# A change to a kernel

A Trainium2 kernel in raw Bass. Each change is traced through the code before it is run; then its result is given, and at the end why.

## The inputs

From the reference program:

~~~python
D_MODEL = 1024
BATCH = 1
SEQ = 256
DEPTH = 2
GRID_W = 64
CTX_LEN = 256
N_EVEN = (DEPTH + 1) // 2
N_ODD = DEPTH // 2
HEAD_DIM = 64
ATTN_HEADS = (D_MODEL // 2) // HEAD_DIM
ATTN_KV_HEADS = ATTN_HEADS // 4
ATTN_GROUP = ATTN_HEADS // ATTN_KV_HEADS
WINDOW = 128
ATTN_BLOCK = 128
ROPE_BASE = 10000.0
HGRN_EXPAND = 128
HGRN_WIDTH = D_MODEL // 2
HGRN_HEADS = HGRN_WIDTH // HGRN_EXPAND
HGRN_DK = HGRN_EXPAND
HGRN_DV = HGRN_EXPAND
CHUNK = 64
RET_HEADS = 4
RET_DK = D_MODEL // RET_HEADS
RET_DV = 2 * RET_DK
RET_BASE = 10000.0
FFN_HIDDEN = -(-8 * D_MODEL // (3 * 256)) * 256
A_Q = ATTN_HEADS * HEAD_DIM
A_KV = ATTN_KV_HEADS * HEAD_DIM
EVEN_PARTS = (('a_q', A_Q), ('a_k', A_KV), ('a_v', A_KV), ('b_q', HGRN_WIDTH), ('b_ff', HGRN_WIDTH),
              ('b_fb', HGRN_WIDTH), ('b_i', HGRN_WIDTH), ('b_g', HGRN_WIDTH))
EVEN_IN = A_Q + 2 * A_KV + 5 * HGRN_WIDTH
EVEN_OUT = A_Q + HGRN_HEADS * HGRN_DV
ODD_OUT = RET_HEADS * RET_DV
EPS = 1e-6
DN_HEADS = 8
def setup_inputs(seed=0):
    out = dict(first_inputs(seed))
    for name, value in second_inputs(seed + 1).items():
        if name != "x":
            out[name + "_2"] = value
    return out
def setup_inputs(seed=0):
    import zlib
    import numpy as np
    out = dict(_drawn_inputs(seed))
    spreads = {}
    factors = {'norm_g': 4.031,
     'attn_qk_norm_g': 8.0,
     'attn_sink': 8.0,
     'hgrn_out_norm_g': 8.0,
     'hgrn_lb': 8.0,
     'norm_mix_2': 4.818,
     'dn_norm_2': 7.643,
     'swa_q_norm_2': 8.0,
     'swa_k_norm_2': 8.0,
     'swa_sinks_2': 3.885,
     'norm_ffn_2': 3.041,
     'ffn_conv_b_2': 5.245}
    for name, (base, spread) in spreads.items():
        noise = np.random.default_rng([zlib.crc32(name.encode()), seed]).standard_normal(out[name].shape)
        drawn = base * np.exp(spread * noise) if base else spread * noise
        out[name] = jnp.asarray(drawn.astype(out[name].dtype))
    for name, factor in factors.items():
        out[name] = (out[name] * factor).astype(out[name].dtype)
    return out
~~~

## The kernel

This version passes the check below. Parts that the changes do not touch are left out, as marked.

~~~python
from contextlib import ExitStack
import numpy as np
import concourse.bass as bass
from concourse import mybir
F32 = mybir.dt.float32
I32 = mybir.dt.int32
U8 = mybir.dt.uint8
ALU = mybir.AluOpType
ACT = mybir.ActivationFunctionType
AXX = mybir.AxisListType.X
P = 128
D = 1024
KD = D // P
# ... lines 14 to 20 left out
EVEN_HEADS, HD = 8, 64
HG = 4
# ... lines 23 to 82 left out
class Plan:
# ... lines 84 to 89 left out
        self.who, self.bank, self.before, self.last = "", [], [], {}
# ... lines 91 to 108 left out
    def free_jobs(self, stage, n, engine="A"):
# ... lines 110 to 112 left out
    def weights(self, stage, jobs_per_tile, engine="A"):
# ... lines 114 to 118 left out
    def ring_used(self, kind, n, halves):
        which = ("tile", self.tiles // 2 % RING) if halves == 2 else ("half", self.tiles % (2 * RING))
# ... lines 121 to 148 left out
    def pairs(self, stage, groups, after=None):
# ... lines 150 to 159 left out
                self.free_jobs(f"{after}{p - 1}", 1)
        if after:
            self.free_jobs(f"{after}3", 1)
MOD_GROUPS = [(layer, g) for layer in range(4) for g in range(3)]
MOD_SUM_AFTER = {"even": (13,), "odd": (8, 15, 24, 38)}
MOD_EARLY = 8
MOD_UP_SUM, MOD_DOWN_SUM = {8: 3, 18: 4}, {3: 5, 7: 6, 11: 7}
MOD_ODD = (12, 5, 5, 6)
def up_slabs(q):
    return 1 if q != 8 and q < 21 else 0
DOWN_SLABS = (2, 2, 2, 2, 2, 2, 2, 2, 3, 3, 2, 0)
# ... lines 171 to 179 stand in the diff
    a = Plan()
    a.slab_tiles("modA", 2)
    a.free_jobs("xT", KD)
    a.slab_tiles("modA2", 2)
    a.free_jobs("norm0", 1)
    def tiles(where, stages, engine="A"):
        job = 0
        for name, jobs in stages:
            a.start(name)
            for n in jobs:
                for left in range(n, 0, -1):
# ... lines 191 to 200 left out
    for slot in range(SLOTS):
# ... lines 202 to 204 left out
        for j, k in fill_at(slot):
            if (j, k) == (0, 0):
                a.start(f"head{slot // PER_ROUND}")
            if k == 0:
                a.add(f"head{slot // PER_ROUND}", "A")
# ... lines 210 to 214 left out
        if slot in PARTS:
# ... lines 216 to 236 left out
    for l in range(2):
# ... lines 238 to 245 left out
        a.add(f"dn_z@{l}", "A")
        a.add(f"dn_z@{l}", "A")
        a.add(f"dn_cum@{l}", "V")
        a.tile_used()
        a.add(f"dn_z@{l}", "A")
        a.add(f"dn_z@{l}", "A")
# ... lines 252 to 273 left out
    def link(self, ins):
        self.n += 1
        ins.then_inc(self.sem, 1)
        self.eng.wait_ge(self.sem, self.n)
# ... lines 278 to 283 left out
def first_then_second_block(nc, a, out):
    pl = make_plan()
    DEPTH2 = a["w_in_2"].shape[0]
    with ExitStack() as ctx:
# ... lines 288 to 301 left out
        mod_w = sb("mod_w", [P, 2, 2048])
# ... lines 303 to 305 left out
        st = sb("st", [P, 512])
# ... lines 307 to 325 left out
        mx = ctx.enter_context(nc.psum_tensor("mx", [P, 4, 512], F32))
# ... lines 327 to 341 left out
        cat = view(10240, 4, 1024)
        x_tok = cat
# ... lines 344 to 418 left out
        mod_used, mod_red, mod_sb, mod_t, mod_c = sem("mod_slabs_used"), sem("mod_summed"), sem("mod_rows_sb"), sem("mod_cols_ps"), sem("mod_cols_sb")
# ... lines 420 to 425 left out
        st_p1, st_p6, st_p7, st_p2, st_x, st_z = (sem(f"st_{n}") for n in (
            "product1", "product6", "product7", "product2", "x_full", "z_full"))
# ... lines 428 to 439 left out
        norm_h, h_ready = sem("norm_scaled"), sem("h_ready")
        merged = sem("merged")
        qk_ss, qk_rs, qk_ready = sem("qk_ss"), sem("qk_rs"), sem("qk_ready")
        att_s, att_m, att_p, att_t, att_pt, att_o, att_d = (sem(f"att_{n}") for n in (
# ... lines 444 to 467 left out
        def _(sp):
# ... lines 469 to 472 left out
            def load_slabs(t):
                while slab.n < len(pl.slab_tile):
# ... lines 475 to 479 left out
                    if i >= 2:
                        sp.wait_ge(mod_used, i - 1)
# ... lines 482 to 509 left out
            for h in range(HG):
# ... lines 511 to 547 left out
            def small_weights(l):
                if l:
                    sp.wait_ge(acc_full, pl.own[f"swa_v@{l - 1}"][-1] + 1)
                else:
                    sp.wait_ge(mod_used, KD * (len(MOD_GROUPS) - 1))
# ... lines 553 to 583 left out
        def _(pe):
# ... lines 585 to 600 left out
            def product(out, w, h, start, stop, ready=lambda k: None, more=False):
                n = w.shape[1]
                for k in range(n):
                    ready(k)
                    ins = nc.tensor.matmul(out, w[:, k, :], h[:, k, :], start=start and k == 0, stop=stop and k == n - 1,
                                           skip_group_check=more)
                return ins
            def emptied(n, who="AV"):
                if "A" in who:
                    need(pe, acc_a, pl.emptied("A", n))
# ... lines 611 to 621 left out
            def first_use(k):
                if fresh[0] is not None:
                    pe.wait_ge(h_ready, KD * fresh[0] + k + 1)
# ... lines 625 to 658 left out
            def down(src, groups, width, ready, after=lambda p: None):
                for p in range(4):
                    banks = [bank() for _ in range(PAIR)]
                    at = 0
                    for g, n in enumerate(groups):
                        w = weights(256, n)
                        for f, b in enumerate(banks):
# ... lines 666 to 676 left out
            def transposed(src, tiles, blocks=1, first=0, last=KD):
                for k in range(first * blocks, last * blocks, blocks):
                    b = bank()
                    for q in range(blocks):
                        for j, i in enumerate(tiles):
# ... lines 682 to 703 left out
            def mod_sum():
                g = summed.next() + 1
                pe.wait_ge(mod_used, KD * g)
                pe.wait_ge(mod_sb, g)
                if g > 3:
                    pe.wait_ge(mod_c, g)
                for j in range(mod_conds(g)):
                    for c in range(4):
                        ins = nc.tensor.matmul(mx[32 * c:32 * c + 32, 3, :], mod_sel[:, j, :],
                                               mod_acc(g, j)[:, 512 * c:512 * c + 512],
                                               start=j == 0, stop=j == mod_conds(g) - 1, tile_position=(0, 32 * c))
                ins.then_inc(mod_red, 1)
            def mod_after(where):
                if where:
# ... lines 718 to 720 left out
                    if job_ in MOD_SUM_AFTER.get(where, ()):
                        mod_sum()
# ... lines 723 to 725 left out
            def norm(use, width, name):
                stage(name)
                b = bank()
                pe.wait_ge(norm_add, 6 * use + 6)
                nc.tensor.matmul(b[:, 0:width], ones, n_sum[:, 0:width], start=True, stop=False)
                pe.wait_ge(norm_sq, KD * use + KD)
                nc.tensor.matmul(b[:, 0:width], ones, n_sq[1][:, 0:width], start=False, stop=True).then_inc(acc_full, 1)
                if use:
                    spare(mx[:, 1, :], 3 if width == 512 else 2)
                fresh[0] = use
            def attention(base, units, fill):
                n = len(units)
                for u in range(n + 3):
# ... lines 739 to 743 left out
                    if 2 <= u <= n + 1:
                        o, blocks = u - 2, units[u - 2][2]
                        pe.wait_ge(att_p, base + o + 1)
# ... lines 747 to 750 left out
                    if u >= 3:
                        o, (_, _, blocks, v) = u - 3, units[u - 3]
                        pe.wait_ge(att_pt, base + o + 1)
                        since(pe, att_d, base, o)
                        for j in range(blocks):
                            ins = nc.tensor.matmul(mx[:, 3, HD * (o % 8):HD * (o % 8 + 1)],
                                                   att_PT[o % 2][:, P * j:P * (j + 1)], v[j],
                                                   start=j == 0, stop=j == blocks - 1)
                        ins.then_inc(att_o, 1)
# ... lines 760 to 784 left out
                    ins = nc.tensor.transpose(b[:, P * j:P * (j + 1)], qk_p[i][:, P * j:P * (j + 1)], ident)
                ins.then_inc(acc_full, 1)
                b = bank()
                nc.tensor.transpose(b[:, 0:P], qk_p[i][:, 512:640], ident).then_inc(acc_full, 1)
            done("even_qkT", 2 * NT)
            units = []
            att_S, att_PT = eS, ePT
            for i in BOTH:
                for kv in range(2):
                    for j in range(4):
                        half = slice(HD * kv, HD * kv + HD)
# ... lines 796 to 802 stand in the diff
                need(pe, hg_st, w)
                kd = e_set[d][3]
                for t in range(NT):
                    ins = nc.tensor.transpose(acc[:, 2, P * t:P * (t + 1)], kd[:, P * t:P * (t + 1)], ident)
                ins.then_inc(hg_kt, 1)
            def scores(h, d):
                need(pe, hg_st, 2 * h + d)
                for t in range(NT):
                    s = slice(P * t, P * (t + 1))
                    for early in (True, False):
                        at = 32 * (early == (d == 1))
# ... lines 814 to 817 left out
            def updates(h, d):
# ... lines 819 to 821 left out
                for c in range(8):
                    half = slice(64 * (c % 2), 64 * (c % 2) + 64)
                    ins = nc.tensor.matmul(acc[:, 2 + c % 2, P * (c // 2):P * (c // 2 + 1)], h_kd[half, d, c // 2, :],
                                           hv[half, c // 2, P * h:P * (h + 1)], start=True, stop=True)
                ins.then_inc(hg_u, 1)
            def outputs(h):
# ... lines 828 to 831 left out
                for t in range(NT):
# ... lines 833 to 835 left out
                    for c in (2 * t, 2 * t + 1):
                        half = slice(64 * (c % 2), 64 * (c % 2) + 64)
                        for dd, first in ((0, c == 0), (1, c == 3)):
                            if not first:
                                ins = nc.tensor.matmul(b[half, P * t:P * (t + 1)], e_q[h % 2][dd][:, 64 * c:64 * c + 64],
                                                       h_S[dd][:, c, :], start=False, stop=dd == (c != 3))
                ins.then_inc(acc_full, 1)
            def recurrence(slot, last):
                for h, t in heads_at(slot):
                    if last and t in (6, 10):
                        keys_by_token(h, t // 10)
                        scores(h, t // 10)
                    elif not last and t in (8, 12):
                        updates(h, t // 12)
                    elif not last and t == 15:
                        outputs(h)
# ... lines 852 to 861 left out
            for slot in range(SLOTS):
                if slot < UNITS:
                    q, k, blocks, v = units[slot]
                    since(pe, att_m, 0, slot - 1)
                    nc.tensor.matmul(mx[:, slot % 2, 0:P * blocks], q, k, start=True, stop=True).then_inc(att_s, 1)
                recurrence(slot, False)
                if slot >= UNITS + 3:
                    recurrence(slot, True)
                for j, kk in fill_at(slot):
                    if (j, kk) == (0, 0):
                        stage(f"head{slot // PER_ROUND}")
                        hw = weights(3 * P)
                    if kk == 0:
                        hb = bank()
# ... lines 876 to 881 stand in the diff
                if 2 <= slot < UNITS + 2:
                    o, blocks = slot - 2, units[slot - 2][2]
                    pe.wait_ge(att_p, o + 1)
                    since(pe, att_pt, 0, o)
                    for j in range(blocks):
                        ins = nc.tensor.transpose(mx[:, 2, P * j:P * (j + 1)], eS[o % 3][:, P * j:P * (j + 1)], ident)
                    ins.then_inc(att_t, 1)
                if 3 <= slot < UNITS + 3:
                    o, (_, _, blocks, v) = slot - 3, units[slot - 3]
                    pe.wait_ge(att_pt, o + 1)
                    since(pe, att_d, 0, o)
                    for j in range(blocks):
                        ins = nc.tensor.matmul(mx[:, 3, HD * (o % 8):HD * (o % 8 + 1)], ePT[o % 2][:, P * j:P * (j + 1)], v[j],
                                               start=j == 0, stop=j == blocks - 1)
                    ins.then_inc(att_o, 1)
                if slot < UNITS + 3:
                    recurrence(slot, True)
                if slot == CAT_SLOT:
                    stage("att_catT")
                    pe.wait_ge(att_d, UNITS)
                    transposed(cat, BOTH, last=KD // 2)
# ... lines 903 to 909 left out
            transposed(cat, BOTH, first=KD // 2)
# ... lines 911 to 914 left out
            def param(l):
                pe.wait_ge(lrow_in, l * 80 + 80)
                for j, n in enumerate((112, 88)):
# ... lines 918 to 927 left out
            def seven_products(f, use, width, up_name, down_name, ffT, mods=False, params=None, final=False):
# ... lines 929 to 934 left out
                h = by_parity(hT)
                B = [[h[:, :, e, 512 - width + w * t:512 - width + w * (t + 1)] for t in range(2)] for e in range(2)]
                T2, T3, T4 = h_sums(w)
                def half(n):
                    return seven(n, w)
                A = {}
                def x_(q):
                    return half(q % 2)
                def z_(q):
                    return half(2 + q % 3)
                def product1(q):
# ... lines 946 to 956 stand in the diff
                    if q == 0:
                        pe.wait_ge(st_ts, in0 + 2)
                    if q >= 3:
                        pe.wait_ge(st_c10, pair0 + q - 2)
                    product(z_(q), A[q][1][0], B[0][1], True, True)
                def product6(q):
                    if q == 0:
                        pe.wait_ge(st_ts, in0 + 3)
                    pe.wait_ge(st_p1s, pair0 + q + 1)
                    product(x_(q), weight_sums(q, 4)[0], T2, False, True, more=True).then_inc(st_p6, 1)
                def product7(q):
                    pe.wait_ge(st_u2s, pair0 + q + 1)
                    product(x_(q), weight_sums(q, 4)[1], T3, False, True, more=True).then_inc(st_p7, 1)
                def product4(q):
                    pe.wait_ge(st_u3s, pair0 + q + 1)
                    product(x_(q), weight_sums(q, 4)[2], B[1][1], False, True, more=True).then_inc(st_x, 1)
                def product3(q):
                    if q == 0:
                        pe.wait_ge(st_ts, in0 + 4)
                    pe.wait_ge(st_c11, pair0 + q + 1)
# ... lines 977 to 984 stand in the diff
                for q in range(1, KF):
                    if q > 1:
                        product1(q)
                    product5(q)
                    product4(q - 1)
                    product6(q)
                    product2(q)
                    if mods and q - 1 in MOD_UP_SUM:
                        mod_turn()
                    if mods and q in MOD_UP_SUM:
                        mod_sum()
# ... lines 996 to 998 left out
                where = {1: half(6), 2: half(0), 4: half(3), 5: half(4), 6: half(5), 7: half(1), 3: half(2)}
                C = by_parity(ffT)
                for n in range(4 * len(CHUNKS)):
# ... lines 1002 to 1011 left out
                    if mods and n in MOD_DOWN_SUM:
                        mod_sum()
# ... lines 1014 to 1022 left out
                    ins = product(where[1], a_[0][0], b_[0][0], first, last)
# ... lines 1024 to 1032 left out
                    ins = product(where[2], a_[0][1], b_[1][0], first, last)
# ... lines 1034 to 1043 left out
                    ins = product(where[4], s4, b_[1][1], first, last)
# ... lines 1045 to 1053 left out
                    ins = product(where[5], a_[1][0], b_[0][1], first, last)
# ... lines 1055 to 1063 left out
                    ins = product(where[6], s2, t2, first, last)
# ... lines 1065 to 1071 left out
                    ins = product(where[7], s3, t3, first, last)
# ... lines 1073 to 1081 left out
                    product(where[3], a_[1][1], t4, first, last).then_inc(st_d if last else w_part, 1)
# ... lines 1083 to 1132 left out
            for l in range(DEPTH2):
# ... lines 1134 to 1159 left out
                for i in range(2):
                    for kv in range(2):
                        for j in range(8):
                            half = slice(HD * kv, HD * kv + HD)
                            units.append((sqT[half, j, P * i:P * (i + 1)], skT[half, 0:P * (i + 1)], i + 1,
                                          [s_v[:, t, HD * kv:HD * kv + HD] for t in range(i + 1)]))
# ... lines 1166 to 1177 left out
                pe.wait_ge(att_d, l * 32 + 64)
# ... lines 1179 to 1190 left out
                for hg in range(2):
                    if hg:
                        pe.wait_ge(fin_n, l * 4 + 2)
                    for c in range(2):
# ... lines 1195 to 1206 left out
                        for j, f in enumerate((16, 8)):
# ... lines 1208 to 1288 left out
        def _(act):
# ... lines 1290 to 1304 left out
            for j, name in enumerate(("ctx", "x")):
# ... lines 1306 to 1312 left out
            def evac(dst, width, func=ACT.Copy, rows_=P, shape=None, first=0, signal=True, **kw):
                if first == 0:
                    job.now = pl.following("A", job.n)
# ... lines 1316 to 1325 left out
            def stage(name):
                assert pl.following("A", job.n) == pl.following("A", pl.job[name_of(name)]), name
# ... lines 1328 to 1342 left out
            def mod_sum():
                g = summed.next() + 1
                act.wait_ge(mod_red, g)
                mod_rows_out(g)
            def mod_after(where):
# ... lines 1348 to 1350 left out
                if job_ in MOD_SUM_AFTER.get(where, ()):
                    mod_sum()
# ... lines 1353 to 1359 left out
            def squares(use, src, ready):
                for f in range(KD):
                    ready(f)
                    if f >= 3:
                        act.wait_ge(norm_add, 6 * use + f - 2)
                    w = 512 if len(src(f).shape) == 3 else 256
                    dst = n_sum if f == 0 else n_sq[f % 2]
                    nc.scalar.activation(dst[:, 0:w].rearrange("p (c t) -> p c t", c=2) if w == 512 else dst[:, 0:w],
                                         src(f), ACT.Square).then_inc(norm_sq, 1)
            def both(f):
                return x[:, :, f, :]
            def latent(f):
                return x[:, 1, f, :]
            def inverse_rms(width):
                evac(n_sq[0][:, 0:width], width, ACT.Ln, bias=eps[:, 0:1], scale=1.0 / D)
# ... lines 1375 to 1382 stand in the diff
                        nc.scalar.activation(hT[:, k, 0:256], hT[:, k, 0:256], ACT.Identity, bias=m[:, 1, at:at + 1])
                    nc.scalar.activation(hT[:, k, 256:512], hT[:, k, 256:512], ACT.Identity,
                                         bias=m[:, 0, at:at + 1]).then_inc(h_ready, 1)
            def norm(use, width, name, after):
                squares(use, both if width == 512 else latent, lambda f: emptied_by_vector(after, f + 1))
                stage(name)
                inverse_rms(width)
                shifted(use, width)
            def attention(base, n, blocks, sink, S, PT, fill):
                for u in range(n + 2):
                    if u < n:
# ... lines 1394 to 1397 left out
                        nc.scalar.activation(st[:, 24 + c:25 + c], sink(u), ACT.Exp,
                                             bias=st[:, 8 + c:9 + c]).then_inc(att_p, 1)
                    if u >= 2:
                        act.wait_ge(att_t, base + u - 1)
                        since(act, att_o, base, u - 3)
# ... lines 1403 to 1416 left out
            squares(0, both, lambda f: act.wait_ge(acc_a, pl.emptied("A", pl.own["xT"][f] + 1)))
# ... lines 1418 to 1437 left out
            rsqrt(st[:, 120:160], st[:, 80:120], st[:, 120:160], 1.0 / HD, qk_rs)
            silu_tanh()
            act.wait_ge(ang_ready, 1)
            nc.scalar.activation(srope[:, :, :], st[:, 464:496].rearrange("p (t f) -> p t f", t=2),
                                 ACT.Sin).then_inc(rope_ready, 1)
            for i in BOTH:
                evac(hv[:, i, :], 512)
                mod_after("even")
            for i in BOTH:
                evac(hg_[:, i, :], 512, ACT.Silu)
                mod_after("even")
            exp_ln()
            for i in BOTH:
# ... lines 1451 to 1457 stand in the diff
                for d in range(2):
                    act.wait_ge(acc_a, pl.emptied("A", pl.own[f"head{h}"][d] + 1))
                    nc.scalar.activation(hf[d][j], hf[d][j], ACT.Tanh, scale=0.5)
                act.wait_ge(acc_a, pl.emptied("A", pl.own[f"head{h}"][2] + 1))
                nc.scalar.activation(hq[j], hq[j], ACT.Silu).then_inc(hg_in, 1)
                exp_ln()
            def log_gates(h, d):
                act.wait_ge(hg_f, 2 * h + d + 1)
                need(act, hg_s, 2 * h + d - 1)
                nc.scalar.activation(e_set[d][1], hf[d][h % 2], ACT.Ln).then_inc(hg_lf, 1)
            def factors(h, d):
# ... lines 1469 to 1471 left out
                nc.scalar.activation(e_q[h % 2][d], h_cum[d], ACT.Exp)
                chain.link(nc.scalar.activation(e[3], e[3], ACT.Exp))
                nc.scalar.activation(e[0], e[0], ACT.Exp).then_inc(hg_e, 1)
            def keys_copied(h, d):
                w = 2 * h + d
                act.wait_ge(hg_kt, w + 1)
                need(act, hg_u, w - 1)
                nc.scalar.activation(h_kd[:, d, :, :], acc[:, 2, :].rearrange("p (t k) -> p t k", t=4),
                                     ACT.Copy).then_inc(hg_kts, 1)
            def recurrence(slot):
                for h, t in heads_at(slot):
# ... lines 1483 to 1489 stand in the diff
                    elif t == 4:
                        factors(h, 1)
                    elif t in (7, 11):
                        keys_copied(h, t // 11)
# ... lines 1494 to 1500 stand in the diff
            def raw_inputs(slot):
                r, s = divmod(slot, PER_ROUND)
                if s == 0 and 0 < r <= HG:
                    evac(hq[(r - 1) % 2], 512)
                if r < HG and s in (3, 6):
                    evac(hf[s // 6][r % 2], 512)
            for slot in range(SLOTS):
                raw_inputs(slot)
                if slot < UNITS:
                    blocks, c = 2 if slot < 16 else 4, slot % 8
                    act.wait_ge(att_m, slot + 1)
                    nc.scalar.activation(eS[slot % 3][:, 0:P * blocks], eS[slot % 3][:, 0:P * blocks], ACT.Exp,
# ... lines 1513 to 1518 stand in the diff
                    act.wait_ge(att_t, slot - 1)
                    since(act, att_o, 0, slot - 3)
                    w = P * (2 if slot - 2 < 16 else 4)
                    nc.scalar.activation(ePT[slot % 2][:, 0:w], mx[:, 2, 0:w], ACT.Copy).then_inc(att_pt, 1)
                recurrence(slot)
                if slot == CAT_SLOT:
                    stage("att_catT")
                    for k in range(KD // 2):
                        evac(hT[:, k, :], 512)
            stage("hg_catT")
# ... lines 1529 to 1571 left out
            def feed_forward(f, width, mods=False):
                w, pair0 = width // 2, KF * f
                silu_tanh()
                def half(n):
                    return seven(n, w)
                p1, u2, u3, g0 = (st_copies[:, j] for j in range(4))
                for q in range(KF + 1):
                    b = q % 2
                    if q < KF:
# ... lines 1581 to 1583 left out
                        nc.scalar.activation(p1[:, b, 0:w], half(b), ACT.Copy).then_inc(st_p1s, 1)
                    if q:
# ... lines 1586 to 1588 left out
                        nc.scalar.activation(st_gate1[:, 1 - b, 0:w], half(1 - b), ACT.Silu).then_inc(st_g1, 1)
                    if q < KF:
# ... lines 1591 to 1593 left out
                        nc.scalar.activation(u2[:, b, 0:w], half(b), ACT.Copy).then_inc(st_u2s, 1)
                    if mods and q - 1 in MOD_UP_SUM:
                        mod_turn()
                    if mods and q in MOD_UP_SUM:
                        mod_sum()
# ... lines 1599 to 1601 left out
                    if q < KF:
# ... lines 1603 to 1605 left out
                        nc.scalar.activation(u3[:, b, 0:w], half(b), ACT.Copy).then_inc(st_u3s, 1)
# ... lines 1607 to 1616 left out
            def down0_done(block):
                p = block // 2
                if block % 2 == 0:
                    if p == 1:
                        mod_sum()
                        mod_turn()
                    if p == 2:
                        mod_sum()
                        mod_turn()
                    if p == 3:
                        mod_sum()
# ... lines 1628 to 1672 left out
            def param(l):
                act.wait_ge(par_ps, l + 1)
                act.wait_ge(st_ff, KF * (l + 2))
                for j, n in enumerate((112, 88)):
# ... lines 1677 to 1684 left out
            for l in range(DEPTH2):
# ... lines 1686 to 1700 left out
                rsqrt(st[:, 120:156], st[:, 80:116], st[:, 120:156], 1.0 / HD, qk_rs)
# ... lines 1702 to 1714 left out
                def between(u):
# ... lines 1716 to 1722 left out
                    elif u == 17:
# ... lines 1724 to 1734 left out
                act.wait_ge(acc_a, pl.emptied("A", pl.own[name_of("dn_z")][3] + 1))
# ... lines 1736 to 1756 left out
                for hg in range(2):
# ... lines 1758 to 1774 left out
                    for n, (dst, b, scale) in enumerate(((vn[0], 0, 1.0), (nwT, 2, -1.0), (dS, 1, 1.0), (vn[1], 3, 1.0))):
# ... lines 1776 to 1793 left out
                act.wait_ge(acc_a, pl.emptied("A", pl.job[name_of("dn_oT")]))
# ... lines 1795 to 1818 left out
        def _(dve):
# ... lines 1820 to 1825 left out
            def job_done(name, n):
                dve.wait_ge(acc_a, pl.emptied("A", pl.own[name_of(name)][n - 1] + 1))
# ... lines 1828 to 1834 left out
            def mod_slabs(n):
                for _ in range(n):
# ... lines 1837 to 1839 left out
                    if k == 0 and g > 1:
                        dve.wait_ge(mod_red, g - 1 if g < 4 else max(3, g - 2))
                    if i:
                        dve.wait_ge(mod_used, i)
# ... lines 1844 to 1851 left out
                    ins.then_inc(mod_used, 1)
# ... lines 1853 to 1856 left out
                link(ins)
            def factor(use, gain):
                at = 8 + 24 * (use % 2)
                for j in range(2 if use < 3 else 1):
                    ins = V.scalar_tensor_tensor(ab[:, use, j], mb[:, use // 2 % 2, j, at:at + KD], 1.0, gain,
                                                 ALU.add, ALU.mult)
                link(ins)
            def add_square(use, f, width):
                dve.wait_ge(norm_sq, KD * use + f + 1)
                if f > 1:
                    dve.wait_ge(norm_add, 6 * use + f - 1)
# ... lines 1868 to 1874 stand in the diff
                    V.scalar_tensor_tensor(hT[:, k, 256:512], x[:, 1, k, :], ab[:, use, 0, k:k + 1],
                                           n_rs[:, width - 256:width], ALU.mult, ALU.mult).then_inc(norm_h, 1)
            def residual(name, conds, use, width, scaled=True, early=None):
                first, m = 16 + 24 * ((use - 1) % 2), mb[:, (use - 1) // 2 % 2]
                for f in range(KD):
                    y = filled(name, f + 1)
                    for c in conds:
                        at = 0 if len(conds) == 1 or c else 256
                        ins = V.scalar_tensor_tensor(x[:, 1 - c, f, :], y[:, at:at + 256], m[:, c, first + f:first + f + 1],
                                                     x[:, 1 - c, f, :], ALU.mult, ALU.add)
                    ins.then_inc(acc_v, 1)
                    if use < 8 and 0 < f < KD - 1:
                        add_square(use, f, width)
                    if early and f == 5:
                        early()
                if scaled:
                    scaled_x(use, width)
            def attention(base, n, blocks, mask, sink, S, out_, between):
                for u in range(n + 3):
                    if u < n:
# ... lines 1895 to 1897 left out
                        link(V.scalar_tensor_tensor(S[u % 3][:, 0:w], mx[:, u % 2, 0:w], HD ** -0.5, mask(u),
# ... lines 1899 to 1902 left out
                    if u >= 3:
                        o = u - 3
                        c = o % 8
                        dve.wait_ge(att_p, base + o + 1)
                        link(V.tensor_tensor(st[:, 32 + c:33 + c], st[:, 16 + c:17 + c], st[:, 24 + c:25 + c], ALU.add))
                        link(V.reciprocal(st[:, 32 + c:33 + c], st[:, 32 + c:33 + c]))
                        dve.wait_ge(att_o, base + o + 1)
                        V.tensor_scalar(out_(o), mx[:, 3, HD * c:HD * c + HD], st[:, 32 + c:33 + c], None,
                                        ALU.mult).then_inc(att_d, 1)
# ... lines 1912 to 1929 left out
            link(V.reciprocal(st[:, 348:352], st[:, 348:352]))
# ... lines 1931 to 1983 left out
            for i in BOTH:
                raw = qk_raw[:, i, :].rearrange("p (h d) -> p h d", h=10)
                t0 = qk_t0.rearrange("p (h d) -> p h d", h=10)
                link(V.tensor_tensor(t0, raw, rep(st[:, 120 + 10 * i:130 + 10 * i], 2, [P, 10, HD]), ALU.mult))
# ... lines 1988 to 1990 left out
                if i in CTX:
                    for v in range(2):
                        V.tensor_tensor(qp[:, v], q0[:, v], rep(erow[:, 0:HD], 1, [P, 4, HD]), ALU.mult)
                    V.tensor_tensor(kp, t0[:, 8:10, :], rep(erow[:, HD:2 * HD], 1, [P, 2, HD]),
# ... lines 1995 to 1997 left out
                V.tensor_tensor(t0[:, 0:8, :], t0[:, 0:8, :], rep(erow[:, 0:HD], 1, [P, 8, HD]), ALU.mult)
                link(V.tensor_tensor(t0[:, 8:10, :], t0[:, 8:10, :], rep(erow[:, HD:2 * HD], 1, [P, 2, HD]), ALU.mult))
# ... lines 2000 to 2003 left out
                link(V.tensor_tensor(t2h, halves, rep(rope[:, 32:64], 1, [P, 20, 32]), ALU.mult))
                c4 = qk_t1.rearrange("p (h g d) -> p h g d", g=2, d=32)
                s4 = qk_raw[:, i, :].rearrange("p (h g d) -> p h g d", g=2, d=32)
                for v in range(2):
                    hs = slice(4 * v, 4 * v + 4)
                    V.tensor_tensor(qp[:, v, :, 0:32], c4[:, hs, 0, :], s4[:, hs, 1, :], ALU.subtract)
                    V.tensor_tensor(qp[:, v, :, 32:64], c4[:, hs, 1, :], s4[:, hs, 0, :], ALU.add)
                V.tensor_tensor(kp[:, :, 0:32], c4[:, 8:10, 0, :], s4[:, 8:10, 1, :], ALU.subtract)
                V.tensor_tensor(kp[:, :, 32:64], c4[:, 8:10, 1, :], s4[:, 8:10, 0, :], ALU.add).then_inc(qk_ready, 1)
                dve.wait_ge(qk_ready, i + 1)
# ... lines 2014 to 2020 stand in the diff
            V.memset(st[:, 352:368], 0.0)
            for d in range(2):
                ins = V.tensor_copy(dg[:, d, :].rearrange("p (n t) -> p n t", t=64),
                                    rep(const("scan")[:, 64 * d:64 * d + 64], 1, [P, 8, 64]))
            link(ins)
            def halves(v):
                return v.rearrange("p (n g t) -> p n g t", g=2, t=32)
            def forget_gates(h):
                dve.wait_ge(hg_in, h + 1)
                for d in range(2):
                    f = hf[d][h % 2]
                    V.tensor_scalar(f, f, f_a[:, h:h + 1], f_b[:, h:h + 1], ALU.mult, ALU.add).then_inc(hg_f, 1)
            def running_sums(h, d):
                w, e, cum_ = 2 * h + d, e_set[d], h_cum[d]
                dve.wait_ge(hg_f, w + 1)
                if h:
                    dve.wait_ge(hg_prod, w - 1)
                V.tensor_scalar(h_kk[d], hf[d][h % 2], -1.0, 1.0, ALU.mult, ALU.add)
                dve.wait_ge(hg_lf, w + 1)
                if d == 0:
                    link(V.tensor_tensor_scan(cum_, dg[:, 0, :], e[1], 0.0, ALU.mult, ALU.add))
                else:
                    link(V.tensor_tensor_scan(cum_[:, ::-1], dg[:, 1, ::-1], e[1][:, ::-1], 0.0, ALU.mult, ALU.add))
                cum = cum_.rearrange("p (n t) -> p n t", t=64)
                ref, last = (32, 63) if d == 0 else (31, 0)
                V.tensor_tensor(e[0].rearrange("p (n t) -> p n t", t=64), cum,
                                cum[:, :, ref:ref + 1].to_broadcast([P, 8, 64]), ALU.subtract)
                V.tensor_tensor(e[3].rearrange("p (n t) -> p n t", t=64),
                                cum[:, :, last:last + 1].to_broadcast([P, 8, 64]), cum, ALU.subtract).then_inc(hg_cum, 1)
            def scaled(h, d):
                w, e, kk, q = 2 * h + d, e_set[d], h_kk[d], e_q[h % 2][d]
                dve.wait_ge(hg_e, w + 1)
                V.tensor_copy(st[:, 352 + 8 * d:360 + 8 * d], q.rearrange("p (n t) -> p n t", t=64)[:, :, (63, 0)[d]])
                V.tensor_tensor(e[3], e[3], kk, ALU.mult)
                V.tensor_tensor(e[0], e[0], hq[h % 2], ALU.mult)
                V.memset(halves(h_kz[d])[:, :, 1 - d, :], 0.0)
                link(V.tensor_tensor(halves(h_kz[d])[:, :, d, :], halves(e[1])[:, :, d, :], halves(kk)[:, :, d, :],
                                     ALU.mult))
                V.tensor_tensor(e[1], e[1], kk, ALU.mult)
                V.tensor_tensor(q, q, hq[h % 2], ALU.mult).then_inc(hg_prod, 1)
# ... lines 2061 to 2082 left out
            def squares(h):
                o = cat[:, :, 512 + P * h:512 + P * (h + 1)]
                job_done(f"hg_o{h}", 1)
                o_sq_ = o_sq.rearrange("p (t e) -> p t e", t=4)
                link(V.tensor_tensor(o_sq_, o, o, ALU.mult))
                V.tensor_reduce(st[:, 368 + 4 * h:372 + 4 * h], o_sq_, axis=AXX, op=ALU.add).then_inc(hg_osq, 1)
            def normed(h):
                o = cat[:, :, 512 + P * h:512 + P * (h + 1)]
                dve.wait_ge(hg_ors, h + 1)
                link(V.tensor_tensor(o, o, rep(st[:, 384 + 4 * h:388 + 4 * h], 2, [P, 4, P]), ALU.mult))
                link(V.tensor_tensor(o, o, rep(erow[:, 128:256], 1, [P, 4, P]), ALU.mult))
                return V.tensor_tensor(o, o, hg_[:, :, P * h:P * (h + 1)], ALU.mult)
            def recurrence(slot):
# ... lines 2096 to 2112 stand in the diff
            def residual_part(f):
                y = filled("even_out_a", f + 1)
                for c in (1, 0):
                    ins = V.scalar_tensor_tensor(x[:, 1 - c, f, :], y[:, 256 * (1 - c):256 * (1 - c) + 256],
# ... lines 2117 to 2122 stand in the diff
                    dve.wait_ge(att_s, slot + 1)
                    since(dve, att_t, 0, slot - 2)
                    link(V.scalar_tensor_tensor(S, mx[:, slot % 2, 0:P * blocks], HD ** -0.5,
                                                win[:, 0, 0:256] if slot < 16 else win[:, (slot - 16) // 8, :],
                                                ALU.mult, ALU.add))
# ... lines 2128 to 2146 stand in the diff
                    factor(1, vcols[:, 104:112])
                if slot - 1 in PARTS:
                    residual_part(PARTS.index(slot - 1))
            def weights_summed(n, tile, pairs):
                s2, s3, s4 = weight_sums(n, pairs)
                f, m = divmod(n, KF + 12)
                if m >= 2:
                    kind, count = ("down" if pl.released[tile - 2][0] == "down" else "part", pl.released[tile - 2][1])
                    if m < KF + 2:
                        dve.wait_ge(st_x, KF * f + m - 1)
                    else:
# ... lines 2158 to 2180 left out
            def seven_products(f, use, width, up_name, down_name, ffT, conds, params=None, mods=False, conv=None):
# ... lines 2182 to 2185 left out
                def half(n):
                    return seven(n, w)
# ... lines 2188 to 2192 left out
                for q in range(KF + 2):
                    b = q % 2
                    if q == 0:
                        dve.wait_ge(h_ready, KD * (use + 1))
                        inputs_summed(in0, [[h[:, :, e, 512 - width + w * t:512 - width + w * (t + 1)] for t in range(2)]
                                            for e in range(2)], h_sums(w))
                    if 1 <= q <= KF:
                        o = q - 1
                        dve.wait_ge(st_u3s, pair0 + o + 1)
                        V.tensor_tensor(ffT[:, o, w:2 * w], half(2 + o % 3), u3[:, o % 2, 0:w], ALU.add).then_inc(st_c11, 1)
                    if q >= 2:
                        o = q - 2
                        dve.wait_ge(st_z, pair0 + o + 1)
                        V.tensor_tensor(ffT[:, o, 0:w], half(2 + o % 3), u2[:, o % 2, 0:w], ALU.add).then_inc(st_c10, 1)
# ... lines 2207 to 2210 left out
                    elif q == KF - 1:
# ... lines 2212 to 2226 left out
                    if conv is not None and q < KF:
# ... lines 2228 to 2231 left out
                        V.tensor_tensor(g0[:, b, 0:w], half(5), p1[:, b, 0:w], ALU.add).then_inc(st_c00, 1)
# ... lines 2233 to 2250 left out
                    if q < KF:
# ... lines 2252 to 2255 left out
                        V.tensor_tensor(g0[:, b, 0:w], half(5), p1[:, b, 0:w], ALU.add).then_inc(st_c00, 1)
# ... lines 2257 to 2263 left out
                where = {1: half(6), 2: half(0), 4: half(3), 5: half(4), 6: half(5), 7: half(1), 3: half(2)}
                t1, u2, u3 = st_t1[:, 0:w], st_u2[:, 0:w], st_u3[:, 0:w]
                first, m = 16 + 24 * (use % 2), mb[:, use // 2 % 2]
                for n in range(12):
# ... lines 2268 to 2312 left out
                    for block in (2 * p, 2 * p + 1):
                        if use < 7 and 0 < block < KD - 1:
                            add_square(use + 1, block, width)
# ... lines 2316 to 2320 left out
            for h in range(RET):
                mod_slabs(MOD_ODD[h])
                for last, v in enumerate((rq[:, 2 * h:2 * h + 2, :], rk[:, 2 * h:2 * h + 2, 256:512])):
# ... lines 2324 to 2361 left out
            for l in range(DEPTH2):
# ... lines 2363 to 2374 left out
                def query_keys(i):
# ... lines 2376 to 2378 left out
                    link(V.tensor_tensor(raw, raw, rep(st[:, 120 + 18 * i:138 + 18 * i], 2, [P, 18, HD]), ALU.mult))
                    V.tensor_tensor(raw[:, 0:16, :], raw[:, 0:16, :], rep(brow[:, 16:80], 1, [P, 16, HD]), ALU.mult)
                    link(V.tensor_tensor(raw[:, 16:18, :], raw[:, 16:18, :], rep(brow[:, 80:144], 1, [P, 2, HD]), ALU.mult))
# ... lines 2382 to 2408 left out
                def gates(u):
# ... lines 2410 to 2414 left out
                    elif u == 5:
# ... lines 2416 to 2420 left out
                        link(V.reciprocal(st[:, 216:232], st[:, 216:232]))
                        dve.wait_ge(gc_in, l + 1)
                        link(V.tensor_scalar(st[:, 232:248], st[:, 216:232], -1.0, None, ALU.mult))
                    elif u == 16:
# ... lines 2425 to 2428 left out
                    elif u == 19:
# ... lines 2430 to 2432 left out
                attention(l * 32 + 32, 32, lambda u: 1 if u < 16 else 2,
                          lambda u: swa[:, 128:256] if u < 16 else swa,
                          lambda u: brow[:, 144 + u % 16:145 + u % 16], sS,
                          lambda u: oswa[:, u // 16, HD * (u % 16):HD * (u % 16) + HD], gates)
# ... lines 2437 to 2550 left out
~~~

## The check

Each version is built for the chip and then run in the instruction-level simulator with its race detector on. The run must end, and the outputs must be finite and agree with the reference within bounds. A version can fail by a data race, a semaphore race, a deadlock, NaN or inf, wrong values, a read of memory that it has not written, or a refusal by the build. The simulator fills memory that was never written with NaN and refuses most reads of bytes that still belong to an earlier tile. The race detector takes semaphore waits and drains, with what follows from them, as order. Queue order serves between TensorE's matmuls and transposes, except in the row-tile case below; on another engine it does not order a compute instruction's write after an earlier compute instruction's read, whatever the distance. It also counts as data races, when nothing orders them, two engines on one PSUM bank and 32-partition quadrant, reads included; two matmuls from different row tiles of one tiling mode into one bank and quadrant; and two Pool instructions in which different Q7 cores both read or both write the same 16 partitions, the cores being counted from each operand's start partition. A wait on an engine's compute instruction covers its earlier compute instructions. Most reads of SBUF or PSUM bytes last written under another tensor's name are refused, padding included.

## Change 1, to the kernel above

~~~diff
--- before.py
+++ after.py
@@ -171,9 +171,11 @@
 UNITS, PER_ROUND, SLOTS = 32, 8, 51
 CAT_SLOT, PARTS = 35, (36, 37, 38, 40, 42, 45, 48, 49)
 def heads_at(slot):
-    return [(h, slot - PER_ROUND * (h + 1)) for h in range(HG) if 0 <= slot - PER_ROUND * (h + 1) <= 18]
+    return [(h, slot - PER_ROUND * (h + 1)) for h in range(HG) if 0 <= slot - PER_ROUND * (h + 1) <= 3 * PER_ROUND]
 def fill_at(slot):
     return [] if slot >= UNITS else [divmod(3 * (slot % PER_ROUND) + n, KD) for n in range(3)]
+def block_order(use):
+    return (0, 2, 4, 6, 1, 3, 5, 7) if use % 2 else range(KD)
 def mod_conds(g):
     return 2 if g < 4 else 1
 def make_plan():
@@ -796,7 +798,6 @@
                         blocks = 2 if i in CTX else 4
                         units.append((eqT[half, j, P * i:P * (i + 1)], ekT[half, 0:P * blocks], blocks,
                                       [v_raw[:, t, HD * kv:HD * kv + HD] for t in range(blocks)]))
-            mod_sum()
             def keys_by_token(h, d):
                 w = 2 * h + d
                 pe.wait_ge(hg_prod, w + 1)
@@ -876,6 +877,8 @@
                     ins = nc.tensor.matmul(hb, hw[:, kk, P * j:P * (j + 1)], hT[:, kk, :], start=kk == 0, stop=kk == KD - 1)
                     if kk == KD - 1:
                         ins.then_inc(acc_full, 1)
+                if slot == 0:
+                    mod_sum()
                 if slot == 1:
                     mod_turn()
                     pe.wait_ge(mod_c, 3)
@@ -946,11 +949,11 @@
                     A[q] = half_weights(KD)
                     if q >= 2:
                         pe.wait_ge(st_g1, pair0 + q - 1)
-                    product(x_(q), A[q][0][0], B[0][0], True, True, (lambda k: pe.wait_ge(h_ready, KD * use + 2 * k + 1)) if q == 0
+                    product(x_(q), A[q][0][0], B[0][0], True, True, (lambda k: pe.wait_ge(h_ready, KD * use + k + 1)) if q == 0
                             else lambda k: None).then_inc(st_p1, 1)
                 def product2(q):
                     need(pe, st_c00, pair0 + q if q else 0)
-                    product(half(5), A[q][0][1], B[1][0], True, True, (lambda k: pe.wait_ge(h_ready, KD * use + 2 * k + 2)) if q == 0
+                    product(half(5), A[q][0][1], B[1][0], True, True, (lambda k: pe.wait_ge(h_ready, KD * use + KD // 2 + k + 1)) if q == 0
                             else lambda k: None).then_inc(st_p2, 1)
                 def product5(q):
                     pe.wait_ge(st_ws, sum0 + q + 1)
@@ -977,8 +980,8 @@
                     product(z_(q), A[q][1][1], T4, False, True, more=True).then_inc(st_z, 1)
                 fresh[0] = None
                 product1(0)
+                product1(1)
                 product2(0)
-                product1(1)
                 product5(0)
                 product6(0)
                 product7(0)
@@ -1375,8 +1378,8 @@
                 act.wait_ge(acc_a, pl.emptied("A", job.now + 1))
                 nc.scalar.activation(n_rs[:, 0:width], n_sq[0][:, 0:width], ACT.Exp, scale=-0.5).then_inc(norm_rs, 1)
             def shifted(use, width):
-                for k in range(KD):
-                    act.wait_ge(norm_h, KD * use + k + 1)
+                for n, k in enumerate(block_order(use)):
+                    act.wait_ge(norm_h, KD * use + n + 1)
                     at = 24 * (use % 2) + k
                     m = mb[:, use // 2 % 2]
                     if width == 512:
@@ -1451,7 +1454,6 @@
                 evac(eqT[:, :, P * i:P * (i + 1)], 512, shape=("p (j t) -> p j t", dict(j=4)))
                 evac(ekT[:, P * i:P * (i + 1)], P)
             act.wait_ge(even_in, 64)
-            mod_sum()
             def gate_inputs(h):
                 j = h % 2
                 silu_tanh()
@@ -1483,7 +1485,7 @@
                     if t == 0:
                         gate_inputs(h)
                         log_gates(h, 0)
-                    elif t == 1:
+                    elif t == 2:
                         factors(h, 0)
                     elif t == 3:
                         log_gates(h, 1)
@@ -1494,7 +1496,7 @@
                     elif t == 16:
                         stage(f"hg_o{h}")
                         evac(cat[:, :, 512 + P * h:512 + P * (h + 1)], 512, shape=("p (t e) -> p t e", dict(t=4)))
-                    elif t == 17:
+                    elif t == (19 if h < HG - 1 else 17):
                         act.wait_ge(hg_osq, h + 1)
                         rsqrt(st[:, 384 + 4 * h:388 + 4 * h], st[:, 368 + 4 * h:372 + 4 * h], st[:, 384 + 4 * h:388 + 4 * h],
                               1.0 / P, hg_ors)
@@ -1513,6 +1515,8 @@
                                          bias=st[:, 8 + c:9 + c], accum_out=st[:, 16 + c:17 + c])
                     nc.scalar.activation(st[:, 24 + c:25 + c], erow[:, 256 + c:257 + c], ACT.Exp,
                                          bias=st[:, 8 + c:9 + c]).then_inc(att_p, 1)
+                if slot == 0:
+                    mod_sum()
                 if slot == 1:
                     mod_turn()
                 if 2 <= slot < UNITS + 2:
@@ -1868,7 +1872,7 @@
                 V.tensor_tensor(n_sum[:, 0:width], n_sum[:, 0:width], n_sq[f % 2][:, 0:width], ALU.add).then_inc(norm_add, 1)
             def scaled_x(use, width):
                 dve.wait_ge(norm_rs, use + 1)
-                for k in range(KD):
+                for k in block_order(use):
                     if width == 512:
                         V.scalar_tensor_tensor(hT[:, k, 0:256], x[:, 0, k, :], ab[:, use, 1, k:k + 1], n_rs[:, 0:256],
                                                ALU.mult, ALU.mult)
@@ -2014,7 +2018,7 @@
             mod_slabs(2 * KD - MOD_EARLY)
             win = const("win").rearrange("p (t k) -> p t k", t=2)
             job_done("even_qkT", 2 * NT)
-            dve.wait_ge(mod_red, 2)
+            dve.wait_ge(mod_used, 2 * KD)
             for d in range(2):
                 V.memset(h_sc[d], 0.0)
                 V.memset(h_S[d], 0.0)
@@ -2096,17 +2100,17 @@
                 for h, t in heads_at(slot):
                     if t == 0:
                         forget_gates(h)
-                    elif t in (1, 3):
-                        running_sums(h, t // 3)
-                    elif t in (4, 5):
-                        scaled(h, t - 4)
+                    elif t in (2, 3):
+                        running_sums(h, t - 2)
+                    elif t in (4, 6):
+                        scaled(h, t // 6)
                     elif t in (7, 11):
                         masked_scores(h, t // 11)
                     elif t in (9, 13):
                         states(h, t // 13)
-                    elif t == 17:
+                    elif t == (18 if h < HG - 1 else 17):
                         squares(h)
-                    elif t == 18:
+                    elif t == (24 if h < HG - 1 else 18):
                         ins = normed(h)
                         if h == HG - 1:
                             ins.then_inc(cat_ready, 1)
@@ -2117,6 +2121,17 @@
                                                  mb[:, 0, c, 16 + f:17 + f], x[:, 1 - c, f, :], ALU.mult, ALU.add)
                 ins.then_inc(acc_v, 1)
             for slot in range(SLOTS):
+                if slot == 4:
+                    dve.wait_ge(mod_red, 2)
+                if 4 <= slot < UNITS + 4:
+                    o = slot - 4
+                    c = o % 8
+                    dve.wait_ge(att_p, o + 1)
+                    link(V.tensor_tensor(st[:, 32 + c:33 + c], st[:, 16 + c:17 + c], st[:, 24 + c:25 + c], ALU.add))
+                    link(V.reciprocal(st[:, 32 + c:33 + c], st[:, 32 + c:33 + c]))
+                    dve.wait_ge(att_o, o + 1)
+                    V.tensor_scalar(cat[:, o // 8, HD * c:HD * c + HD], mx[:, 3, HD * c:HD * c + HD], st[:, 32 + c:33 + c], None,
+                                    ALU.mult).then_inc(att_d, 1)
                 if slot < UNITS:
                     blocks, c = 2 if slot < 16 else 4, slot % 8
                     S = eS[slot % 3][:, 0:P * blocks]
@@ -2128,19 +2143,7 @@
                     link(V.reduce_max(st[:, 40 + c:41 + c], S, AXX))
                     V.tensor_scalar(st[:, 8 + c:9 + c], st[:, 40 + c:41 + c], erow[:, 256 + c:257 + c], -1.0,
                                     ALU.max, ALU.mult).then_inc(att_m, 1)
-                if slot < UNITS:
-                    recurrence(slot)
-                if 3 <= slot < UNITS + 3:
-                    o = slot - 3
-                    c = o % 8
-                    dve.wait_ge(att_p, o + 1)
-                    link(V.tensor_tensor(st[:, 32 + c:33 + c], st[:, 16 + c:17 + c], st[:, 24 + c:25 + c], ALU.add))
-                    link(V.reciprocal(st[:, 32 + c:33 + c], st[:, 32 + c:33 + c]))
-                    dve.wait_ge(att_o, o + 1)
-                    V.tensor_scalar(cat[:, o // 8, HD * c:HD * c + HD], mx[:, 3, HD * c:HD * c + HD], st[:, 32 + c:33 + c], None,
-                                    ALU.mult).then_inc(att_d, 1)
-                if slot >= UNITS:
-                    recurrence(slot)
+                recurrence(slot)
                 if slot == CAT_SLOT:
                     dve.wait_ge(mod_c, 3)
                     mod_cols(0, 16, 32, 0)
~~~

### Trace

1. Hunks in order, without judgement.
 - `heads_at` upper limit 18 → 24; new `block_order(use)`, evens then odds for an odd `use`.
 - PE: the `mod_sum()` ahead of the slot loop moves into slot 0, after the fill (`mx` bank 3, `mod_red`).
 - PE: `product1`/`product2` `h_ready` thresholds change; `product1(1)` goes ahead of `product2(0)`.
 - ACT: `shifted` follows `block_order`; `mod_sum()` moves into slot 0; `factors(h, 0)` t 1 → 2; the RMS of heads 0-2 t 17 → 19.
 - DVE: `scaled_x` follows `block_order`; the wait `mod_red >= 2` before the memsets becomes `mod_used >= 16`; `running_sums` at t 2, 3; `scaled` at t 4, 6; `squares` at 18 and `normed` at 24 for heads 0-2; the attention output moves from slot o+3 to the head of slot o+4, behind `mod_red >= 2` at slot 4; one `recurrence(slot)` after the scores.

2. `heads_at`. Head 3 has t = slot - 32, and the last slot is 50, so t reaches 18 only. Its own branches are 17 (`squares`, ACT RMS) and 18 (`normed`). Heads 0, 1, 2 reach t = 24 at slots 32, 40, 48, all below 51. The PE tests are `t in (6, 10)`, `t in (8, 12)`, `t == 15`, so larger t adds nothing there. The plan's lines near this loop are left out, so a use of `heads_at` there cannot be checked.

3. PE and ACT `mod_sum`. The sum before this one is g = 1 (after job 13 of "even"), so this one is g = 2. PE waits `mod_used >= 16` and `mod_sb >= 2`. DVE issues `mod_slabs(2 * KD - MOD_EARLY)` before its slot loop, and its new wait `mod_used >= 2 * KD` = 16 agrees with that total. ACT has done `mod_sum` g = 1 earlier. ACT slot 0 waits `att_m >= 1`, which comes from DVE slot 0 on `att_s`, and PE issues `att_s` before its `mod_sum`. ACT then waits `mod_red >= 2`. No cycle.

4. Can `mx` bank 3 collide? PE writes it at slot 0, ACT reads it in `mod_rows_out(2)` at slot 0. The next PE write is attention output 0 at slot 3, behind `pe.wait_ge(att_pt, o + 1)` = 1. ACT posts `att_pt` 1 at slot 2, after its slot 0 read; a wait on an engine's instruction covers earlier ones. Ordered.

5. What did `mod_red >= 2` protect on DVE? It ordered DVE writes after PE's read of `mod_acc(2, j)`. The writes now ahead of it are `h_sc`, `h_S`, columns of `st`, the scan constants, and `eS` in slots 0-3; ACT also exponentiates `eS[0]` before its `mod_sum`. The first `cat` write is output 0 at slot 4, directly behind the wait. The two conditions of `mod_acc` hold 2 × 2048 floats, the size of `cat` (4 × 1024), which fits a wait placed there. The allocation of `mod_acc`, `eS`, `h_sc` is left out; no printed line shows an overlap. The `mod_used >= 16` wait is DVE's own completion, which orders the memsets after its slab reads. ACT's own later writes (`hf` at slot 3, `ePT` at slot 2) follow its `mod_red` wait.

6. Attention output one slot later: does the loop still turn? The body of `since` is left out; its calls read as a wait for the given count.
 - Slot 4: DVE waits `att_p >= 1`, `att_o >= 1`; PE posted `att_o` 1 at slot 3. DVE posts `att_d` 1. PE at slot 4 writes output 1 behind `since(pe, att_d, 0, 1)`. DVE does this before waiting for `att_s` 5, so it depends on nothing later.
 - Slot 20: DVE drains o = 16 on `att_o >= 17`, posted by PE slot 19; PE output 17 needs `att_d` 17. It matches.
 - Slot 34: PE output 31 needs `att_d` 31, from DVE o = 30 at slot 34. Slot 35: DVE o = 31 posts 32, and PE at `CAT_SLOT` waits `att_d >= UNITS`. `4 <= slot < 36` gives 32 trips.
 PE writes and DVE reads of bank 3 alternate by these two semaphores, so no collision arises.

7. Column reuse in `st`, period 8. DVE reads columns 16+c and 24+c of unit o at slot o+4; ACT rewrites them for unit o+8 only after `att_m >= o + 9`, posted by DVE four slots later. Column 32+c is read by `tensor_scalar` and rewritten eight units on, with several `link` waits between. `eS[slot % 3]` keeps its `att_t` guard of slot-2. Closed.

8. Recurrence timing, `log_gates` and sums. ACT: t0 `log_gates(h,0)`, t2 `factors(h,0)`, t3 `log_gates(h,1)`, t4 `factors(h,1)`. DVE: t0 gates, t2 and t3 sums, t4 and t6 scaled. Head 1 at slot 18 (t = 2): DVE waits `hg_prod >= 1`, posted by head 0's `scaled` at slot 12. At slot 19 it waits `hg_prod >= 2`, from slot 14. ACT's `log_gates(1,1)` needs `hg_s` 2; the `hg_s` increment is in left-out lines, but heads run oldest first, so head 0's t = 11 `masked_scores` precedes head 1's t = 3 work on DVE. ACT likewise does `keys_copied(0,1)` first. Progress holds.

9. Does `scaled(h,1)` at t = 6 still feed PE? Keys and scores for d = 1 are at t = 10 behind `hg_prod >= 2h + 2`. For d = 0, t = 4 precedes t = 6. Overwrites: `st[:, 360:368]` is read by `states(h-1,1)` at that head's t = 13, and the new write falls at its t = 14, where before it was later in the same slot. `h_kz[1]` is rewritten after the prior head's masked scores, which follow PE's reads. Before `running_sums`, `e[0]`, `e[3]` and `h_kk` are covered by the `hg_prod` wait. `hf[0][h%2]` is replaced only two heads later, and `hq` likewise.

10. `squares` at t = 18. ACT's evacuation is t = 16. Head 2: `squares` slot 42, RMS slot 43, `normed` slot 48; head 3: 49, 49, 50. `hg_osq` and `hg_ors` increase in head order. `normed(2)` precedes `normed(3)`, whose increment `cat_ready` covers both. The one order that flips is `squares(h)` against `states(h+1, 0)` (t = 9). The places of `o_sq` and the temporaries of `states` are left out; nothing printed connects them.

11. Block order. With odd `use`, DVE writes 0,2,4,6,1,3,5,7 and increments `norm_h` once a block; ACT's n-th pass waits n+1 and takes the same k. `product1` reads `B[0][0]`, even blocks: matmul k reads block 2k, which is the (k+1)-th ready; threshold `KD*use + k + 1` fits. `product2` reads odd blocks: k = 0 is block 1, fifth ready, threshold +5; k = 3 is block 7, +8. Is `use` odd in every `seven_products`? The gate column is `16 + 24 * (use % 2)`, the next norm is `use + 1`, and `residual` uses `(use - 1) % 2` for its own following norm; the feed-forward gates are the second set, so `use` is 1, 3, 5, 7. The calls themselves are left out. Even uses keep the natural order that `first_use` expects.

12. `product1(1)` before `product2(0)`. It reads even blocks, already waited for. Its weights were taken between the same neighbours of loads, and `A[0]` was already held across it. It writes `half(1)` with start; the Trainium skill's PSUM page says a start clears the bits of the whole bank × quadrant. `product6(0)`, the first accumulation into `half(0)`, comes after `product1(1)` in both orders, so that pair's bit state is unchanged. `product2` keeps `half(5)`. Against ACT's read of `half(0)`: no wait separated `product1(1)` from it before either, as `product2(0)`'s waits concern `h_ready` of the past norm. The norm's own bank was read by ACT before any `h_ready`. `st_p1` still counts in q order.

13. Weighing. No cycle, no threshold mismatch and no overwritten operand was found in printed lines. The riskiest access is the set of writes now ahead of `mod_red >= 2`; for `cat` it closes on `if slot == 4: dve.wait_ge(mod_red, 2)`, and for the memsets on `dve.wait_ge(mod_used, 2 * KD)` as far as the layout is shown. The second risk is `o_sq` in its new place. The forecast is a pass.

Verdict before the run: it passes the check (chance of passing: 80 in 100).

### Result

The version passed the check. It also gave the right result on a Trainium2 chip.

## Why change 1 passed

A near version failed with a data race:

~~~text
RaceCondition: Single-core race (core 0)
WRITE(mod_w) without proper synchronization with prior op READ(mod_w) which is DVE instruction #121, but this WRITE is only synchronized with DVE instructions through #119.
[cut]
~~~

From that version to this one:

~~~diff
--- before.py
+++ after.py
@@ -2019,4 +2019,5 @@
             win = const("win").rearrange("p (t k) -> p t k", t=2)
             job_done("even_qkT", 2 * NT)
+            dve.wait_ge(mod_used, 2 * KD)
             for d in range(2):
                 V.memset(h_sc[d], 0.0)
~~~

The place most easily broken is the start of the DVE recurrence set-up. The old `dve.wait_ge(mod_red, 2)` stood before the memsets of `h_sc` and `h_S`. PE posts that sum only after `pe.wait_ge(mod_used, KD * g)`, 16 for g = 2, so the wait also covered DVE's own reads of the weight slabs. The change moves the `mod_red` wait to slot 4 and puts `dve.wait_ge(mod_used, 2 * KD)`, also 16, in the old place.

The near version differs by that one line. Its message names a write of `mod_w` ordered only through DVE #119, while DVE #121 still reads `mod_w`. The writer's name is cut. Likely it is one of the first writes after the missing wait, the `tensor_copy` of the scan constants into `dg`, laid over `mod_w`; the layout is left out. The deciding rule comes from the check's text: queue order on an engine other than TensorE does not order a compute instruction's write after an earlier compute instruction's read. `ins.then_inc(mod_used, 1)` ends each slab step, so the 16th increment orders all 16 steps before the memsets. In the passing kernel before the change, the `mod_red` wait gave this order through PE.

Later writes that needed PE's sum finished, `cat` likely among them, still have `mod_red >= 2` in front at slot 4.

The trace in hindsight. Step 5 decided it: the `mod_used >= 16` wait "orders the memsets after its slab reads".
Step 9 is false in "`e[0]`, `e[3]` and `h_kk` are covered by the `hg_prod` wait": DVE itself posts `hg_prod`, while PE reads `e_set[d][3]` in `keys_by_token` at t = 6 and 10. Likely the wait in `masked_scores`, left out, covers that.
Step 10 is false in "The one order that flips": `normed(h)`, moved from t = 18 to 24, also passes head h+1's t = 11 and t = 13 work.
Steps 2, 4 (the bank of `mod_turn`), 5, 6, 8, 10 and 11 rested partly on left-out lines. The pass settles their doubts for the check; the near run shows that a later write does reuse `mod_w`.

To carry over. When a cross-engine wait is moved later, list what it ordered transitively, including the waiting engine's own earlier reads on DVE, and check that a nearer wait still covers each write left ahead of it.
